# A change to a kernel

A Trainium2 kernel in Tile. Each change is traced through the code before it is run; then its result is given, and at the end why.

## The inputs

From the reference program:

~~~python
D_MODEL = 1024
BATCH = 1
SEQ = 256
DEPTH = 2
HEAD_DIM = 64
BRANCH_WIDTH = 512
N_BRANCH = 4
SSM_HEADS = 8
SSM_HEAD_DIM = 64
SSM_INNER = SSM_HEADS * SSM_HEAD_DIM
SSM_GROUPS = 2
SSM_STATE = 128
SSM_CONV = 4
SSM_CHUNK = 256
SSM_CONV_CH = SSM_INNER + 2 * SSM_GROUPS * SSM_STATE
FOX_HEADS = 8
MOBA_HEADS = 8
MOBA_BLOCK = 256
MOBA_TOPK = 3
MOBA_Q_BLOCK = 64
DSA_HEADS = 8
IDX_HEADS = 4
IDX_DIM = 64
DSA_TOPK = 256
Q_BLOCK = 128
ROPE_THETA = 10000.0
FFN_HIDDEN = -(-8 * D_MODEL // (3 * 256)) * 256
EPS = 1e-6
IN_SPLITS = (
    SSM_INNER, SSM_INNER, SSM_GROUPS * SSM_STATE, SSM_GROUPS * SSM_STATE, SSM_HEADS,
    FOX_HEADS * HEAD_DIM, FOX_HEADS * HEAD_DIM, FOX_HEADS * HEAD_DIM, FOX_HEADS,
    MOBA_HEADS * HEAD_DIM, MOBA_HEADS * HEAD_DIM, MOBA_HEADS * HEAD_DIM,
    DSA_HEADS * HEAD_DIM, DSA_HEADS * HEAD_DIM, DSA_HEADS * HEAD_DIM,
    IDX_HEADS * IDX_DIM, IDX_DIM, IDX_HEADS,
)
D_IN = sum(IN_SPLITS)
CTX_LEN = 256
GRID_W = 64
A_HEADS = 4
def setup_inputs(seed=0):
    out = dict(first_inputs(seed))
    for name, value in second_inputs(seed + 1).items():
        if name != "x":
            out[name + "_2"] = value
    return out
def setup_inputs(seed=0):
    import zlib
    import numpy as np
    out = dict(_drawn_inputs(seed))
    spreads = {}
    factors = {'b_gate': 4.639,
     'norm1_g_2': 3.804,
     'ln_v_g_2': 6.679,
     'ln_v_b_2': 8.0,
     'b_s_2': 8.0,
     'q_norm_g_2': 8.0,
     'k_norm_g_2': 8.0,
     'lam_q1_2': 3.173,
     'lam_k1_2': 197.168,
     'lam_q2_2': 6.094,
     'lam_k2_2': 189.168,
     'subln_g_2': 5.692,
     'conv_b_2': 8.0,
     'ln_c_g_2': 8.0,
     'ln_c_b_2': 37.693,
     'ffn_conv_b_2': 8.0,
     'norm2_g_2': 3.944}
    for name, (base, spread) in spreads.items():
        noise = np.random.default_rng([zlib.crc32(name.encode()), seed]).standard_normal(out[name].shape)
        drawn = base * np.exp(spread * noise) if base else spread * noise
        out[name] = jnp.asarray(drawn.astype(out[name].dtype))
    for name, factor in factors.items():
        out[name] = (out[name] * factor).astype(out[name].dtype)
    return out
~~~

## The kernel

This version passes the check below. Parts that the changes do not touch are left out, as marked.

~~~python
import math
from contextlib import ExitStack, contextmanager
import numpy as np
import concourse.bass as bass
import concourse.tile as tile
from concourse import mybir
F32 = mybir.dt.float32
FR = mybir.dt.float32r
AF = mybir.ActivationFunctionType
ALU = mybir.AluOpType
AX = mybir.AxisListType
PSUM = bass.MemoryType.PSUM
D = 1024
T = 256
HID = 2816
NH = HID // 128
# ... lines 17 to 22 left out
UNIT = 1024
# ... lines 24 to 32 left out
def n_units(key, w, cols, kt, per):
    out = []
    for k0 in range(0, kt, per):
        out.append((key + (k0,), w, k0, min(per, kt - k0), cols))
    return out
def first_units(l):
# ... lines 39 to 41 left out
    for nm, c in (("dq", C_DQ), ("dk", C_DK), ("dv", C_DV), ("mq", C_MQ), ("mk", C_MK), ("mv", C_MV)):
        u += n_units((nm,), w, rng(c, 512), 8, 2)
    for nm, c in (("fq", C_FQ), ("fk", C_FK)):
        u += [((nm, m), w, 0, 8, rng(c + 128 * m, 128)) for m in range(4)]
# ... lines 46 to 53 left out
    u += n_units(("cvv",), ("w_in_2", 0), rng(B_VV, 512), 8, 2) if l else n_units(("ck",), ("w_in_2", 0), rng(B_K, 512), 8, 2)
    for m in range(NH):
        u.append((("g", m), ("w_ffn_in", l), 0, 8, rng(128 * m, 128)))
        u.append((("up", m), ("w_ffn_in", l), 0, 8, rng(HID + 128 * m, 128)))
    for s in range(2):
        u += n_units(("fo", s), ("w_ffn_out", l), rng(512 * s, 512), NH, 2)
    if l == 0:
        u += n_units(("cq",), ("w_in_2", 0), rng(B_Q, 512), 8, 2)
    return u
def second_units(l):
    w = ("w_in_2", l)
    u = []
    for m in range(2):
        u.append((("ca", m), w, 0, 8, rng(B_CA + 128 * m, 128)))
        u.append((("cg", m), w, 0, 8, rng(B_CG + 128 * m, 128)))
    for nm, c in (("k", B_K), ("q", B_Q), ("vv", B_VV)):
        u += n_units((nm,), w, rng(c, 512), 8, 2)
    u += n_units(("v",), w, rng(B_V, 256), 8, 4)
    u += [(("u", m), w, 0, 8, rng(B_U + 128 * m, 128)) for m in range(2)]
    for s, k0 in wo_order(l):
        u.append((("wo", s, k0), ("w_out_2", l), k0, 2, rng(512 * s, 512)))
    for part in ffn_parts(l):
        for m in part:
            u.append((("g", m), ("w_gate_2", l), 0, 8, rng(128 * m, 128)))
            u.append((("up", m), ("w_val_2", l), 0, 8, rng(128 * m, 128)))
        for s in range(2):
            for k0 in range(part[0], part[-1] + 1, 2):
                u.append((("fo", s, k0), ("w_down_2", l), k0, min(2, part[-1] + 1 - k0), rng(512 * s, 512)))
    return u
def wo_order(l):
    late = [(s, k) for s in range(2) for k in (2, 4)]
    early = [(s, k) for s in range(2) for k in (0, 6)]
    return early + late if l else early[:2] + late[:2] + early[2:] + late[2:]
def ffn_parts(l):
    return (range(0, 11), range(11, 22)) if l == 0 else (range(0, NH),)
def unit_size(u):
    return u[3] * len(u[4])
class Pack:
# ... lines 92 to 95 left out
    def add(self, name, width, fn):
        self.at[name] = (self.n, width)
        self.items.append((name, fn))
# ... lines 99 to 102 left out
    def fill(self, inp):
        out = np.empty((128, self.n), np.float32)
        for name, fn in self.items:
            o, w = self.at[name]
            out[:, o:o + w] = fn(inp)
# ... lines 108 to 124 left out
def second_params(l):
# ... lines 126 to 132 left out
    for nm in ("lam_q1", "lam_k1", "lam_q2", "lam_k2"):
        p.add(nm, 64, lambda i, nm=nm: bc(i[nm + "_2"][l]))
# ... lines 135 to 139 left out
    p.add("fconv_w", 66, lambda i: i["ffn_conv_w_2"][l].reshape(3, NH, 128).transpose(2, 1, 0).reshape(128, 66))
    p.add("fconv_b", NH, lambda i: cols_of(i["ffn_conv_b_2"][l]))
# ... lines 142 to 177 left out
class Stream:
    def __init__(self, k, layers, ahead=3):
        self.k = k
        self.units = []
        for dram, units in layers:
            o = 0
            for u in units:
                self.units.append((u[0], unit_size(u), dram, o))
# ... lines 186 to 189 left out
    def _load(self):
        i = self.loaded
        _, n, dram, o = self.units[i]
# ... lines 193 to 196 left out
    def _split(self):
        i = self.split
        while self.loaded < len(self.units) and self.loaded <= i + 2:
# ... lines 200 to 202 left out
        hi = self.k.wp.tile([128, UNIT], FR, tag="hi", name=f"hi_{i}", bufs=self.k.HL)
        lo = self.k.wp.tile([128, UNIT], FR, tag="lo", name=f"lo_{i}", bufs=self.k.HL)
        with self.k.behind(self.k.SB):
            nc.scalar.activation(hi[:, :n], raw[:, :n], AF.Copy)
        eng = nc.gpsimd if self.k.lo_pool and i % self.k.lo_pool == 0 else nc.vector
        with self.k.behind(self.k.SB):
            eng.tensor_sub(lo[:, :n], raw[:, :n], hi[:, :n].bitcast(F32))
        self.parts[i] = (hi, lo)
        self.split += 1
    def pre(self, n=None):
        goal = min(len(self.units), self.used + (self.ahead if n is None else n))
        while self.split < goal:
            self._split()
    def next(self, key, hold=False):
        i = self.used
        assert self.units[i][0] == key, (self.units[i][0], key)
        self.pre(1)
        if not hold:
            self.pre()
        self.used += 1
        return self.parts.pop(i)
class Kern:
    RAW = 5
    GAP = 0
    MPOOL = (1,)
    BRF = 0
    WOSIDE = 2
# ... lines 230 to 235 stand in the diff
    SIDE2 = 5
    WM_AHEAD = 2
    HL = 3
    NSLOT = 20
    TMP = {256: 7, 576: 2, 512: 8}
    def __init__(self, nc, tc, ctx, dr, stop=None):
        self.nc, self.tc, self.dr = nc, tc, dr
        self.stop = stop
        e = ctx.enter_context
        self.cp = e(tc.tile_pool(name="const", bufs=1))
        self.wp = e(tc.tile_pool(name="wts", bufs=4))
        self.sp = e(tc.tile_pool(name="slots", bufs=self.NSLOT))
        self.tp = e(tc.tile_pool(name="tmp", bufs=3))
        self.mp = e(tc.tile_pool(name="psmm", bufs=4, space=PSUM))
        self.ap = e(tc.tile_pool(name="psax", bufs=4, space=PSUM))
        self.dp = e(tc.tile_pool(name="scratch", bufs=1, space=bass.MemoryType.DRAM))
        self.x = self.cp.tile([128, 2, D], F32, name="x")
        self.xc = self.cp.tile([128, 2, D], F32, name="xc")
        self.ident = self.cp.tile([128, 128], F32, name="ident")
        for h in range(2):
            for t in range(2):
                sl = slice(512 * h, 512 * h + 512)
                nc.sync.dma_start(self.x[:, t, sl], dr["x"][128 * t:128 * t + 128, sl])
        nc.sync.dma_start(self.ident, dr["ident"])
        self.ones = self.cp.tile([128, 1], F32, name="ones")
        nc.gpsimd.memset(self.ones, 1.0)
        self.nh = self.cp.tile([128, 1], F32, name="neghalf")
        nc.gpsimd.memset(self.nh, -0.5)
        self.par = {}
        self.uid = 0
# ... lines 266 to 272 stand in the diff
    @contextmanager
    def behind(self, on=True):
        with ExitStack() as es:
            for i in self.front if on else ():
                es.enter_context(self.tc.issue_after(i))
            yield
    def nm(self, s):
        self.uid += 1
        return f"{s}_{self.uid}"
    def slot(self, name, dtype=F32):
        return self.sp.tile([128, 1024], dtype, tag="s", name=self.nm(name))
    def tmp(self, name, n, dtype=F32, bufs=3):
        size = 512 if n == 384 else n
        return self.tp.tile([128, n], dtype, tag=f"t{size}", name=self.nm(name), bufs=self.TMP[size])
    def junk(self):
        return self.tp.tile([128, 512], mybir.dt.bfloat16, tag="t256", name=self.nm("junk"), bufs=self.TMP[256])
    def small(self, name, n, bufs=4):
        return self.tp.tile([128, n], F32, tag=f"m_{name}", name=self.nm(name), bufs=bufs)
    def mm_ps(self):
        return self.mp.tile([128, 512], F32, tag="mm", name=self.nm("mm"))
    def ax_ps(self):
        return self.ap.tile([128, 512], F32, tag="ax", name=self.nm("ax"))
    def row(self, name, l):
        t = self.tp.tile([128, D], F32, tag="row", name=self.nm("row"), bufs=2)
        self.nc.sync.dma_start(t, self.dr["rows"][ROW_AT[(name, l)]:ROW_AT[(name, l)] + 1, :].to_broadcast([128, D]))
        return t
    def params(self, which, l):
        p = first_params(l) if which == "f" else second_params(l)
        t = self.tp.tile([128, p.n], F32, tag="par" + which, name=self.nm("par"), bufs=1)
# ... lines 302 to 307 left out
    def split_ps(self, src, hi, lo, scale=None):
        nc = self.nc
        if scale is None:
            nc.scalar.activation(hi, src, AF.Copy)
            nc.vector.tensor_sub(lo, src, hi.bitcast(F32))
        else:
            nc.scalar.activation(hi, src, AF.Copy, scale=scale)
            nc.vector.scalar_tensor_tensor(lo, src, scale, hi.bitcast(F32), op0=ALU.mult, op1=ALU.subtract)
# ... lines 316 to 322 left out
    def norm_acts(self, ntok):
        per = 1024 // ntok
        out = []
        for _ in range(8 // per):
            hi, lo = self.slot("hThi", FR), self.slot("hTlo", FR)
            for k in range(per):
                o = slice(ntok * k, ntok * k + ntok)
                out.append((hi[:, o], lo[:, o]))
        return out
    def norm_T(self, x, q4, acts, tok0, gain, shift=None):
        with self.tc.high_priority(offset=self.HP if tok0 == 0 else self.GHP[1]):
            self.norm_T_body(x, q4, acts, tok0, gain, shift)
    def norm_T_body(self, x, q4, acts, tok0, gain, shift):
        nc = self.nc
        rs = self.inv_rms(q4)
        dg = self.tmp("dg", 256)
        nc.vector.tensor_mul(dg.rearrange("p (t c) -> p t c", t=2), self.ident[:, None, :].to_broadcast([128, 2, 128]),
                             rs[:, :, None].to_broadcast([128, 2, 128]))
        for kp in range(4):
# ... lines 342 to 347 left out
            for kk in range(2):
                k = 2 * kp + kk
                src = ps[:, 256 * kk:256 * kk + 256]
                hi, lo = (a[:, tok0:tok0 + 256] for a in acts[k])
                g = gain[:, k:k + 1]
                if shift is None:
                    a = nc.scalar.activation(hi, src, AF.Copy, scale=g)
                    b = nc.vector.scalar_tensor_tensor(lo, src, g, hi.bitcast(F32), op0=ALU.mult, op1=ALU.subtract)
                else:
                    v = self.tmp("nv", 256)
                    a = nc.scalar.activation(v, src, AF.Identity, scale=g, bias=shift[:, k:k + 1])
                    nc.vector.tensor_copy(hi, v)
                    b = nc.vector.tensor_sub(lo, v, hi.bitcast(F32))
                if k == self.FRONT:
                    self.front = [a.ins, b.ins]
    def run_side(self, n=1):
        for lane in self.lanes:
            for _ in range(n):
                while lane:
                    try:
                        next(lane[0])
                        break
                    except StopIteration:
                        lane.pop(0)
    def drain_side(self):
        while any(self.lanes):
            self.run_side()
    def finish(self, gen):
        while any(gen in lane for lane in self.lanes):
            self.run_side()
    def fill(self, n):
        for _ in range(n):
            self.filled += 1
            with self.behind():
                if self.filler is not None and next(self.filler, "end") == "end":
# ... lines 383 to 389 left out
    def proj_T(self, key, ps, acts, nk=8, width=128, m=0, part=None):
        hi, lo = self.st.next(key) if part is None else part
        for k in range(nk):
            o = k * width + 128 * m
            self.mm3(ps, (hi[:, o:o + 128], lo[:, o:o + 128]), acts[k], k == 0, k == nk - 1)
    def proj_T_held(self, keys, pss, acts, order):
        parts = [self.st.next(key, hold=True) for key in keys]
        for g in order:
            o = slice(256 * g, 256 * g + 256)
            sub = [(a[:, o], b[:, o]) for a, b in acts]
            for part, ps in zip(parts, pss):
                self.proj_T(None, ps[:, o], sub, part=part)
    def proj_N(self, key, acts, width, k0=0, per=2, side=1, kbs=None, ps=None, last=True, held=0):
        nt = acts[0][0].shape[-1] // 128
        first = ps is None
        ps = ps or [self.mm_ps() for _ in range(nt)]
        nk = len(acts)
        kbs = list(kbs or range(0, nk, per))
        def some(part, kb, ts):
            hi, lo = part
            for t in ts:
                tt = slice(128 * t, 128 * t + 128)
                for k in range(kb, min(nk, kb + per)):
                    o = (k - kb) * width
                    ah, al = acts[k]
                    self.mm3(ps[t][:, :width], (ah[:, tt], al[:, tt]), (hi[:, o:o + width], lo[:, o:o + width]),
                             first and k == kbs[0], last and k == min(nk, kbs[-1] + per) - 1)
        for kb in kbs[:len(kbs) - held]:
            some(self.st.next(key + (k0 + kb,)), kb, range(nt))
            self.run_side(side)
        if held:
            parts = [(self.st.next(key + (k0 + kb,), hold=True), kb) for kb in kbs[-held:]]
            for t in range(0, nt, nt // 2):
                for part, kb in parts:
                    some(part, kb, range(t, t + nt // 2))
        return ps
    def rope_nat(self, ps, dst, heads, cos, sin, halves):
        nc = self.nc
        w = heads * 64
        a = self.tmp("ra", 512)
# ... lines 430 to 433 left out
        b = self.tmp("rb", 512)
# ... lines 435 to 455 left out
    def post_norm(self, x, key, acts, gain):
# ... lines 457 to 459 left out
        for s in range(2):
            sl = slice(512 * s, 512 * s + 512)
            ps = self.proj_N(key(s), acts, 512)
# ... lines 463 to 466 left out
            for t in range(2):
                yg[s, t] = self.tmp("yg", 512)
                nc.vector.tensor_mul(yg[s, t], ps[t], gain[:, sl])
        self.fill(self.GAP)
        for s, t in ((0, 0), (0, 1), (1, 0), (1, 1)):
          with self.tc.high_priority(offset=self.HP):
            sl = slice(512 * s, 512 * s + 512)
# ... lines 474 to 486 left out
    def first_layer(self, x, x4, l, done=None):
        nc = self.nc
        P = self.params("f", l)
        hT = self.norm_acts(256)
        self.norm_T(x, x4, hT, 0, P["norm_mix_pre"])
        if done is not None:
# ... lines 493 to 503 left out
        causal = self.cst["causal"]
        rope = self.cst["rope"].rearrange("p (n t d) -> p n t d", n=4, t=2)
        hb = self.small("hb", 32, bufs=2)
        nc.vector.tensor_scalar(hb, P["b_gate"], 0.5, None, op0=ALU.mult)
        lane = self.lanes[0]
        ps = self.proj_N(("idx",), hT, 340, per=3)
        inat, wi, v16 = [], [], self.small("v16", 32, bufs=2)
        for t in range(2):
            n = self.tmp("inat", 384, bufs=2)
            self.rope_nat(ps[t], n[:, :320], 5, rope[:, 0, t], rope[:, 1, t], 1)
            nc.gpsimd.tensor_copy(n[:, 320:384], n[:, 256:320])
            w = self.small("wi", 4)
            nc.vector.tensor_scalar(w, ps[t][:, 320:324], 0.5, None, op0=ALU.mult)
            nc.vector.tensor_add(v16[:, 16 * t:16 * t + 16], ps[t][:, 324:340], P["dtff_b"])
            inat.append(n)
            wi.append(w)
        sel = self.small("sel", 384, bufs=1)
        g_idx = self.dsa_index(inat, wi, sel)
        lane.append(g_idx)
        g_small = self.small_scan(P, v16)
        lane.append(g_small)
        def natural(key):
            ps = self.proj_N((key,), hT, 512)
            v = self.slot(key)
            for t in range(2):
                nc.scalar.activation(v[:, 512 * t:512 * t + 512], ps[t], AF.Copy)
            return v
        def roped(key, scaled):
            ps = self.proj_N((key,), hT, 512)
            nat = self.slot(key + "n")
            for t in range(2):
                self.rope_nat(ps[t], nat[:, 512 * t:512 * t + 512], 8, rope[:, 2 * scaled, t], rope[:, 2 * scaled + 1, t], 1)
            return [nat[:, :512], nat[:, 512:]]
        def direct(key, scale):
            o = self.slot(key)
            for m in range(0, 4, 2):
                ps = self.mm_ps()
                for j in range(2):
                    self.proj_T((key, m + j), ps[:, 256 * j:256 * j + 256], hT)
                    self.run_side()
                nc.scalar.activation(o[:, 256 * m:256 * m + 512], ps, AF.Copy, scale=scale)
            return o
        ys = {}
        for n, (a, b, c) in ((3, ("dq", "dk", "dv")), (2, ("mq", "mk", "mv"))):
            qn = roped(a, 1)
            kn = roped(b, 0)
            qT, kT = self.slot(a), self.slot(b)
            self.transpose_to(qn, qT, 4)
            v = natural(c)
            self.transpose_to(kn, kT, 4)
            if n == 3:
                self.finish(g_idx)
            y = self.slot("y")
            m = sel if n == 3 else causal
            g = self.causal_attn(qT, kT, v, lambda h, m=m: (m[:, :128], [(m[:, 128:384],)]), y)
            lane.append(g)
            ys[n] = (y, g)
        qT = direct("fq", -0.125)
        kT = direct("fk", 1.0)
        v = natural("fv")
        self.finish(g_small)
        y = self.slot("y")
        g = self.fox(qT, kT, v, y)
        lane.append(g)
        ys[1] = (y, g)
        xbc = [self.slot("xbc") for _ in range(2)]
        for m in range(8):
# ... lines 571 to 573 left out
            self.proj_T(("xbc", m), u, hT)
# ... lines 575 to 581 left out
            self.run_side()
        zt = self.slot("z")
        for m in range(4):
            if m % 2 == 0:
                ps = self.mm_ps()
            self.proj_T(("z", m), ps[:, 256 * (m % 2):256 * (m % 2) + 256], hT)
            if m % 2:
                th = self.tmp("ra", 512)
                nc.scalar.activation(th, ps, AF.Tanh, scale=0.5)
                nc.vector.scalar_tensor_tensor(zt[:, 256 * (m - 1):256 * (m + 1)], th, 1.0, ps, op0=ALU.add, op1=ALU.mult)
            self.run_side()
        y = self.slot("y")
        g = self.ssm(P, xbc, zt, y)
        lane.append(g)
        ys[0] = (y, g)
        mg = [self.slot("mg") for _ in range(2)]
        for n in (3, 2, 1, 0):
            y, g = ys.pop(n)
            gt = [self.slot("gt") for _ in range(2)]
            for m in range(8):
# ... lines 602 to 604 left out
                self.proj_T(("gate", n, m), p, hT)
                nc.scalar.activation(gt[m // 4][:, 256 * (m % 4):256 * (m % 4) + 256], p, AF.Tanh, scale=0.5,
                                     bias=hb[:, 8 * n + m:8 * n + m + 1])
                self.run_side(2)
                if l == 0 and m % 2:
                    self.fill(1)
                if m == 6:
                    self.finish(g)
                    yh, yl = self.slot("yh", FR), self.slot("yl", FR)
                    for i in range(2):
                        o = slice(512 * i, 512 * i + 512)
                        self.split_ps(y[:, o], yh[:, o], yl[:, o])
            acts = [(yh[:, 256 * k:256 * k + 256], yl[:, 256 * k:256 * k + 256]) for k in range(4)]
            for m in range(4):
                ps = self.mm_ps()
                part = self.st.next(("br", n, m))
                for j in range(2):
                    self.proj_T(None, ps[:, 256 * j:256 * j + 256], acts, nk=4, width=256, m=j, part=part)
                o = slice(512 * (m % 2), 512 * (m % 2) + 512)
# ... lines 624 to 626 left out
                else:
                    t2 = self.tmp("ra", 512)
                    nc.vector.scalar_tensor_tensor(t2, gg, 1.0, ps, op0=ALU.add, op1=ALU.mult)
                    nc.gpsimd.tensor_add(dst, dst, t2)
                self.run_side(2)
                self.fill(self.BRF)
        self.drain_side()
        acts = []
        for i in range(2):
            hi, lo = self.slot("mh", FR), self.slot("ml", FR)
            for j in range(2):
                o = slice(512 * j, 512 * j + 512)
                self.split_ps(mg[i][:, o], hi[:, o], lo[:, o], 0.5)
            acts += [(hi[:, 256 * k:256 * k + 256], lo[:, 256 * k:256 * k + 256]) for k in range(4)]
        self.ctx_norm(256)
        x4 = self.post_norm(x, lambda s: ("wo", s), acts, g_post)
        done = self.ctx_proj(("ck", "cvv")[l])
        if self.stop == ("f", l, "mix"):
            return x4, done
        hT = self.norm_acts(256)
# ... lines 647 to 659 stand in the diff
        done = {}
        if ntok == 512 and part[0] == 0:
            done = {("g", 0): self.mm_ps(), ("up", 0): self.mm_ps(), ("g", 1): self.mm_ps()}
            self.proj_T_held(list(done), list(done.values()), hT, (0, 1))
        for i, m in enumerate(part):
            if i % per == 0:
                hi, lo = self.slot("hh", FR), self.slot("hl", FR)
            pg = done.get(("g", m)) or self.mm_ps()
            pu = done.get(("up", m)) or (pg[:, 256:] if ntok == 256 else self.mm_ps())
            pg = pg[:, :ntok]
            if ("g", m) not in done:
                self.proj_T(("g", m), pg, hT)
            if ("up", m) not in done:
                self.proj_T(("up", m), pu, hT)
# ... lines 674 to 680 stand in the diff
        nc = self.nc
        gh, th, tt = self.tmp("gh", 256), self.tmp("th", 256), self.tmp("tt", 256)
        nc.scalar.activation(gh, pg, AF.Copy, scale=0.5)
        nc.scalar.activation(th, pg, AF.Tanh, scale=0.5)
        nc.vector.scalar_tensor_tensor(tt, th, 1.0, pu, op0=ALU.add, op1=ALU.mult)
        self.hid_split(tt, gh, hi, lo)
    def hid_split(self, tt, gh, hi, lo):
        nc = self.nc
        nc.gpsimd.tensor_mul(tt, tt, gh)
        nc.scalar.activation(hi, tt, AF.Copy)
        nc.gpsimd.tensor_sub(lo, tt, hi.bitcast(F32))
    def dsa_index(self, inat, wi, sel):
        nc = self.nc
        qk = self.slot("iqk")
        self.transpose_to([inat[0], inat[1]], qk, 3)
        yield
        work = []
        for t in range(2):
            w = 128 * (t + 1)
            rl = self.slot("rl")
# ... lines 701 to 708 left out
            acc = self.tmp("isc", 256)
# ... lines 710 to 716 left out
            work.append(acc[:, :w])
# ... lines 718 to 724 left out
        for t, o in ((0, slice(0, 128)), (1, slice(128, 384))):
# ... lines 726 to 728 left out
    def causal_attn(self, qT, kT, v, mask, y):
        nc = self.nc
        pe = {}
        def score(h):
            i, p0 = h // 2, 64 * (h % 2)
            ps = self.ax_ps()
            q = qT[p0:p0 + 64, 256 * i:256 * i + 256]
            k = kT[p0:p0 + 64, 256 * i:256 * i + 256]
            nc.tensor.matmul(ps[:, 0:128], q[:, :128], k[:, :128], start=True, stop=True)
            nc.tensor.matmul(ps[:, 128:384], q[:, 128:], k, start=True, stop=True)
            sm = self.tmp("sm", 384)
# ... lines 740 to 752 left out
            p = self.tmp("p", 384)
            for t, o in ((0, slice(0, 128)), (1, slice(128, 384))):
                nc.scalar.activation(p[:, o], sm[:, o], AF.Exp, scale=-1.0, bias=mx[:, t:t + 1], accum_out=sums[:, t:t + 1])
            nc.vector.reciprocal(rc, sums)
            for t, o in ((0, slice(0, 128)), (1, slice(128, 384))):
                nc.vector.tensor_scalar(p[:, o], p[:, o], rc[:, t:t + 1], None, op0=ALU.mult)
            pe[h] = p
        def trans(h):
# ... lines 761 to 765 left out
            pt = self.tmp("pt", 384, bufs=4)
            nc.scalar.activation(pt, ps[:, :384], AF.Copy)
            pe[h] = pt
        def pv(i):
# ... lines 770 to 781 left out
            o = slice(256 * i, 256 * i + 256)
# ... lines 783 to 794 left out
    def small_scan(self, P, v16):
        nc = self.nc
        n = 32
        s = lambda nm: self.small(nm, n, bufs=1)
# ... lines 799 to 815 left out
        self.dt8 = self.cp.tile([128, 16], F32, tag="dt8", name=self.nm("dt8"), bufs=2)
        vals = self.cp.tile([128, 32], F32, tag="vals", name=self.nm("vals"), bufs=2)
# ... lines 818 to 830 left out
        cs = self.tmp("cs", 256)[:16, :]
        nc.vector.tensor_copy(cs, ps[:16, :256])
        csd = self.dp.tile([16, 256], F32, tag="csd", name=self.nm("csd"), bufs=2)
# ... lines 834 to 839 left out
        self.nacs = self.cp.tile([128, 32], F32, tag="nacs", name=self.nm("nacs"), bufs=2)
        nc.vector.tensor_scalar(self.nacs, ps[:, :32], -1.0, None, op0=ALU.mult)
        yield
    def bcast_cs(self, r0):
        nc = self.nc
        out = []
        for half in range(2):
            b = self.slot("bc")
# ... lines 848 to 850 left out
            out.append(b)
        return out
    def diag(self, bcs, sign, fill):
        nc = self.nc
        out = []
        for b in bcs:
            d = self.slot("dg")
# ... lines 858 to 861 left out
            out.append(d)
        return out
    def fox(self, qT, kT, v, y):
# ... lines 865 to 871 left out
        yield from self.causal_attn(qT, kT, v, mask, y)
    def ssm(self, P, xbc, zt, ysb):
# ... lines 874 to 877 left out
        for i in range(2):
            th = self.slot("th")
# ... lines 880 to 885 left out
        xdt = self.slot("xdt")
# ... lines 887 to 894 left out
        for g in range(2):
# ... lines 896 to 911 left out
            for i in range(2):
# ... lines 913 to 921 left out
                o = slice(256 * m, 256 * m + 256)
# ... lines 923 to 925 left out
        sq = self.slot("sq")
# ... lines 927 to 940 left out
        for m in range(4):
            o = slice(256 * m, 256 * m + 256)
# ... lines 943 to 946 left out
    def mods(self, l):
# ... lines 948 to 957 left out
        md = self.dp.tile([2, 2, D], F32, tag="md", name=self.nm("md"), bufs=2)
# ... lines 959 to 961 left out
        def load():
            r, h, k = units[len(loaded)]
            wm = self.wp.tile([128, UNIT], F32, tag="raw", name=f"wm{l}_{r}_{h}_{k}", bufs=self.RAW)
            nc.sync.dma_start(wm, dr["w_mod"][l, r, h, k // 2])
            loaded.append(wm)
        for i, (r, h, k0) in enumerate(units):
            nw = 2 if l == 0 or r < 2 else 1
            while len(loaded) <= min(47, i + self.WM_AHEAD):
                load()
            if h == 0 and k0 == 0:
                col = self.cp.tile([128, 2, 8], F32, tag=f"mcol{r}", name=self.nm("mcol"), bufs=2)
                self.mcol[l, r] = col
            if k0 == 0:
                acc = self.tp.tile([128, 1024], F32, tag="macc", name=self.nm("macc"), bufs=1)
# ... lines 976 to 990 left out
            for which in range(nw):
# ... lines 992 to 994 left out
                o = slice(4 * h, 4 * h + 4)
# ... lines 996 to 1000 left out
    def mod_row(self, l, which, i):
        t = self.tp.tile([128, D], F32, tag="row", name=self.nm("mrow"), bufs=2)
# ... lines 1003 to 1008 left out
    def second_setup(self, l):
        nc = self.nc
        P = self.params("s", l)
        self.P2 = P
        ax = self.cst["axial"].rearrange("p (n t d) -> p n t d", n=2, t=2)
        for nm, sc in (("q", -0.125), ("k", 1.0)):
            g = P[nm + "_norm_g"]
            gs = self.small(nm + "g", 64, bufs=1)
            nc.vector.tensor_scalar(gs, g, sc, None, op0=ALU.mult)
            P[nm + "gs"] = gs
            tabs = self.tp.tile([128, 256], F32, tag=nm + "tab", name=self.nm("tab"), bufs=1)
# ... lines 1020 to 1027 left out
            P[nm + "tab"] = t4
# ... lines 1029 to 1049 left out
    def head_norm(self, P, nm, g, p):
# ... lines 1051 to 1054 left out
        sq, ss = self.tmp("ra", 512), self.small("ss", 8)
        nc.scalar.activation(sq, p, AF.Square)
        n = self.tmp("xn", 512)
        n3 = n.rearrange("p (h d) -> p h d", d=64)
        if g == 0:
            self.rope_nat(p, n, 8, P[nm + "tab"][:, 0, t], P[nm + "tab"][:, 1, t], 2)
        else:
            nc.vector.tensor_mul(n3, p.rearrange("p (h d) -> p h d", d=64),
                                 P[nm + "gs"][:, None, :].to_broadcast([128, 8, 64]))
# ... lines 1064 to 1067 left out
    def qk_heads(self, P, nm, acts, dsts):
        ps = self.proj_N((nm,), acts, 512)
        for g, dst in enumerate(dsts):
            nat = [self.head_norm(P, nm, g, ps[2 * g + t] if g else (ps[t], t)) for t in range(2)]
            self.late.append(lambda nat=nat, dst=dst: self.transpose_to(nat, dst, 4))
    def run_late(self):
        for f in self.late:
            f()
        self.late = []
    def gelu2(self, dst, ps):
        nc = self.nc
        n = ps.shape[-1]
        sq = self.tmp("gsq", n)
# ... lines 1081 to 1084 left out
    def diff_attn(self, P, qT, keys, acts, goal):
# ... lines 1086 to 1088 left out
        def score(h, t):
            pr = []
            sums, rc = self.small("sums", 2), self.small("rc", 2)
            for m in range(2):
                ps = self.ax_ps()
                for j, (kT, _) in enumerate(keys):
                    nc.tensor.matmul(ps[:, 256 * j:256 * j + 256],
                                     qT[64 * m:64 * m + 64, 256 * h + 128 * t:256 * h + 128 * t + 128],
                                     kT[64 * m:64 * m + 64, 256 * h:256 * h + 256], start=True, stop=True)
                mx = self.small("mx1", 1, bufs=6)
                nc.vector.tensor_reduce(mx, ps[:, :W], axis=AX.X, op=ALU.min)
                p = self.tmp("dp", 512, bufs=4)
                nc.scalar.activation(p[:, :W], ps[:, :W], AF.Exp, scale=-1.0, bias=mx, accum_out=sums[:, m:m + 1])
                pr.append(p)
# ... lines 1103 to 1107 left out
        def trans(a):
# ... lines 1109 to 1111 left out
            at = self.tmp("at", 512)
# ... lines 1113 to 1117 left out
                v = keys[k // 2][1]
                nc.tensor.matmul(po[:, 128 * h:128 * h + 128], at[:, 128 * k:128 * k + 128],
                                 v[:, 512 * (k % 2) + 128 * h:512 * (k % 2) + 128 * h + 128], start=k == 0, stop=k == n - 1)
        def sumsq(po, h, s4):
            sq = self.tmp("osq", 256)
            o = slice(128 * h, 128 * h + 128)
            nc.vector.tensor_scalar(sq[:, :128], po[:, o], LIM, -LIM, op0=ALU.min, op1=ALU.max)
            nc.scalar.activation(sq[:, 128:], sq[:, :128], AF.Square, scale=1.0 / 32, accum_out=s4[:, h:h + 1])
        def subln(po, s4):
            on, r4 = self.tmp("on", 512), self.small("or4", 4)
            nc.vector.tensor_scalar(r4, s4, OVER, EPS / 8, op0=ALU.min, op1=ALU.add)
            nc.gpsimd.tensor_tensor(r4, r4, self.nh.to_broadcast([128, 4]), op=ALU.pow)
            nc.vector.scalar_tensor_tensor(r4, s4, OVER, r4, op0=ALU.is_lt, op1=ALU.mult)
            nc.vector.tensor_mul(on.rearrange("p (h d) -> p h d", d=128), po.rearrange("p (h d) -> p h d", d=128),
                                 r4[:, :, None].to_broadcast([128, 4, 128]))
            return on
        def finish(on, t):
            ps = self.ax_ps()
# ... lines 1136 to 1149 stand in the diff
                if ph == 0:
                    po, s4 = self.ax_ps(), self.small("os4", 4)
                at = trans(pa)
                yield
                pv(po, ph, at)
                sumsq(po, ph, s4)
                if ph == 3:
                    late = (subln(po, s4), pt)
                yield
            if late is not None and h == 1:
                finish(*late)
                late = None
            if t is not None:
                prev = (t, h, a)
        if goal:
            self.tails.append(None)
# ... lines 1166 to 1177 stand in the diff
        j = self.tmp("lj", 256)
        nc.scalar.activation(j, src, AF.Copy, accum_out=sm[:, 0:1])
        nc.vector.tensor_scalar(sm[:, 0:1], sm[:, 0:1], -1.0 / 256, None, op0=ALU.mult)
        nc.scalar.activation(dst, src, AF.Identity, bias=sm[:, 0:1])
        nc.scalar.activation(j, dst, AF.Square, accum_out=sm[:, 1:2])
        self.rstd(rs, sm[:, 1:2], 1.0 / 256, eps)
        return rs
    def gmlp(self, P, acts, out):
        nc = self.nc
        ntok = acts[0][0].shape[-1]
        nt = ntok // 128
        ps = self.proj_N(("v",), acts, 256, per=4, side=self.SIDE2)
        vb = []
        for t in range(nt):
            z, v = self.tmp("gz", 256), self.tmp("gv", 256)
            self.gelu2(z, ps[t][:, :256])
            rs = self.layer_norm(z, v, 4.0 * EPS)
            nc.vector.scalar_tensor_tensor(v, v, rs, P["ln_v_g"], op0=ALU.mult, op1=ALU.mult)
            nc.vector.tensor_add(v, v, P["ln_v_b"])
            vb.append(v)
        us = []
        for m in range(2):
            pu = self.mm_ps()
            u = self.tmp("gu", 512)
            self.proj_T(("u", m), pu[:, :ntok], acts)
            self.gelu2(u[:, :ntok], pu[:, :ntok])
            us.append(u)
            self.run_side(self.SIDE2)
        for i in range(2):
# ... lines 1207 to 1212 left out
            ga = self.tmp("ga", 512)
# ... lines 1214 to 1216 left out
            self.split_ps(ga[:, :ntok], *out[i], scale=0.5)
    def conformer(self, P, acts, out):
        nc = self.nc
        ng = acts[0][0].shape[-1] // 256
# ... lines 1221 to 1223 left out
        if ng == 2:
            done = {("ca", 0): self.mm_ps(), ("cg", 0): self.mm_ps(), ("ca", 1): self.mm_ps()}
            self.proj_T_held(list(done), list(done.values()), acts, (1, 0))
        def proj(key):
            ps = done.get(key)
            if ps is None:
                ps = self.mm_ps()
                self.proj_T(key, ps[:, :w], acts)
                self.run_side()
            return ps
        for m in range(2):
            pa, pg = proj(("ca", m)), proj(("cg", m))
            yp, th = self.tmp("yp", 576), self.tmp("cth", 512)
            nc.gpsimd.memset(yp, 0.0)
            nc.scalar.activation(th[:, :w], pg[:, :w], AF.Tanh, scale=0.5)
            y3 = yp.rearrange("p (g c) -> p g c", g=2)
            nc.vector.scalar_tensor_tensor(y3[:, :ng, 15:271], th[:, :w].rearrange("p (g c) -> p g c", g=ng), 1.0,
                                           pa[:, :w].rearrange("p (g c) -> p g c", g=ng), op0=ALU.add, op1=ALU.mult)
            cv = self.tmp("cv", 512)
            cvs.append(cv)
            g = self.conv_taps(P, m, y3[:, :ng], cv[:, :w].rearrange("p (g c) -> p g c", g=ng))
            gens.append(g)
            self.lanes[1 + m].append(g)
        tail = self.conformer_tail(P, gens, cvs, ng, out)
        self.lanes[3].append(tail)
        return tail
    def conv_taps(self, P, m, y, c):
        nc, hw = self.nc, P["hconv"]
        nc.scalar.activation(c, y[:, :, 0:256], AF.Identity, scale=hw[:, 31 * m:31 * m + 1], bias=P["conv_b"][:, m:m + 1])
        ng = y.shape[1]
# ... lines 1254 to 1266 stand in the diff
        while any(g in lane for g in gens for lane in self.lanes):
            yield
        for g in range(ng):
            ps = self.ax_ps()
            for t in range(2):
                for m in range(2):
                    nc.tensor.transpose(ps[:, 256 * t + 128 * m:256 * t + 128 * m + 128],
                                        cvs[m][:, 256 * g + 128 * t:256 * g + 128 * t + 128], self.ident)
            cn = self.tmp("cn", 512)
            for t in range(2):
                c = cn[:, 256 * t:256 * t + 256]
                rs = self.layer_norm(ps[:, 256 * t:256 * t + 256], c)
                nc.vector.tensor_scalar(c, c, rs, None, op0=ALU.mult)
            yield
            ps = self.ax_ps()
            for m in range(2):
                for t in range(2):
# ... lines 1284 to 1286 left out
            for m in range(2):
# ... lines 1288 to 1290 left out
                th = self.tmp("cth", 256)
                nc.scalar.activation(th, c, AF.Tanh, scale=0.5)
                nc.vector.scalar_tensor_tensor(c, th, 1.0, c, op0=ALU.add, op1=ALU.mult)
                hi, lo = (a[:, 256 * g:256 * g + 256] for a in out[6 + m])
                self.split_ps(c, hi, lo, scale=0.5)
            yield
    def convffn_unit(self, P):
        nc = self.nc
        def fn(m, pg, pu, hi, lo):
            w, b = P["hfw"], P["hfb"]
            n = pg.shape[-1]
            gh, th = self.tmp("gh", n), self.tmp("th", n)
# ... lines 1303 to 1308 left out
            self.hid_split(th, gh, hi, lo)
        return fn
    def gated_add(self, xs, key, acts, gates, k0=0, sums=True, out=None, pss=None):
        nc = self.nc
        x4 = [self.small("x4", 4) for _ in xs] if sums else None
        for s in range(2):
            sl = slice(512 * s, 512 * s + 512)
            ps = self.proj_N(key(s), acts, 512, k0=k0, held=self.HELD if s and sums else 0) if pss is None else pss(s)
            for g, x in enumerate(xs):
                for t in range(2):
                  with self.tc.high_priority(offset=self.GHP[g]):
                    y = self.tmp("xn", 512)
# ... lines 1321 to 1324 left out
                    if out is not None:
                        nc.sync.dma_start(out[128 * t:128 * t + 128, sl], x[:, t, sl])
        return x4
    def ctx_norm(self, ntok):
        if self.P2 is None:
# ... lines 1330 to 1332 left out
        gain, shift = self.mod_cols(0, 1, 0, self.P2["norm1_g"])
        self.norm_T(self.xc, self.xc4, self.ctx_acts, ntok - 256, gain, shift)
    def ctx_proj(self, key):
        nc = self.nc
        ps = self.proj_N((key,), self.ctx_acts, 512)
        d = self.dp.tile([128, 1024], F32, tag=key, name=self.nm(key), bufs=1)
        self.ctx_out[key] = d
        def keep(i, fn):
            o = self.tmp("keep", 512)
            fn(o)
            nc.gpsimd.dma_start(d[:, 512 * i:512 * i + 512], o)
        def done():
            if key == "cvv":
                for t in range(2):
                    keep(t, lambda o, t=t: nc.scalar.activation(o, ps[t], AF.Copy))
            else:
                nat = [self.head_norm(self.P2, key[1:], 1, ps[t]) for t in range(2)]
                def later():
                    for i in range(2):
# ... lines 1352 to 1357 stand in the diff
        return t
    def second_layer(self, xs, x4, l, out=None):
        P = self.P2 if l == 0 else self.second_setup(l)
        ng = 2 if l == 0 else 1
        ntok = 256 * ng
        if l == 0:
            hT = hkv = self.ctx_acts
            todo = (0,)
        else:
            hkv = self.norm_acts(512)
            hT = [(a[:, :256], b[:, :256]) for a, b in hkv]
            todo = (0, 1)
        for g in todo:
            gain, shift = self.mod_cols(l, g, 0, P["norm1_g"])
            self.norm_T(xs[g], x4[g], hkv, 256 * g, gain, shift)
        per = 1024 // ntok
        yhl = [(self.slot("yh", FR), self.slot("yl", FR)) for _ in range(8 // per)]
# ... lines 1375 to 1388 stand in the diff
        n = 1 if l == 0 else 2
        for i in range(n):
            kT[i], v[i] = self.slot("k"), self.slot("vv")
        qT[0] = self.slot("q")
        lat = [(a[:, :256], b[:, :256]) for a, b in hT]
# ... lines 1394 to 1402 stand in the diff
            self.nc.scalar.activation(v[i // 2][:, 512 * (i % 2):512 * (i % 2) + 512], ps[i], AF.Copy)
        self.v_ready = True
        self.gmlp(P, hT, acts)
        self.lo_pool = 0
        self.finish(cg)
        pss = [None, None]
        def wo(i):
            s, k = wo_order(l)[i]
            n = sum(1 for a, _ in wo_order(l)[:i] if a == s)
            pss[s] = self.proj_N(("wo", s), acts, 512, kbs=(k,), ps=pss[s], last=n == 3, side=self.WOSIDE)
        early = 4 if l else 2
        while len(self.tails) < 1:
            self.run_side()
        for i in range(early):
            wo(i)
        self.tails.append(None)
        self.drain_side()
        done = [early]
        def slab(s):
            if s and not l:
                wo(done[0])
                return self.proj_N(("wo", 1), acts, 512, kbs=[k for _, k in wo_order(l)[5:]], ps=pss[1], held=3)
            while done[0] < 8 and (s == 1 or done[0] < (6 if l else 4)):
# ... lines 1426 to 1429 left out
        x4 = self.gated_add(xs[:ng], None, acts, gates, pss=slab)
        if self.stop is not None and self.stop == ("s", l, self.stop[2], "mix"):
            return x4
        hT = self.norm_acts(ntok)
        for g in range(ng):
            gain, shift = self.mod_cols(l, g, 1, P["norm2_g"])
            self.norm_T(xs[g], x4[g], hT, 256 * g, gain, shift)
        gates = [self.mod_row(l, g, 1) for g in range(ng)]
        parts = ffn_parts(l)
        for part in parts:
            hid = self.ffn_in(hT, part, self.convffn_unit(P))
            x4 = self.gated_add(xs[:ng], lambda s: ("fo", s), hid, gates, k0=part[0], sums=part is parts[-1] and l == 0, out=out)
        return x4
    def build(self, out):
# ... lines 1444 to 1454 left out
        for l in range(2):
            x4, done = self.first_layer(x, x4, l, done)
            if stop is not None and stop[:2] == ("f", l):
                return dump(x)
        x4 = [x4, None]
        for l in range(2):
            while self.filled < 48 * (l + 1):
                self.fill(1)
            x4 = self.second_layer([x, xc], x4, l, out if l == 1 and stop is None else None)
def pack_stream(inp, units):
# ... lines 1465 to 1467 left out
    for _, w, k0, nk, cols in units:
# ... lines 1469 to 1509 left out
~~~

## The check

Each version is built for the chip and then run in the instruction-level simulator with its race detector on. The run must end, and the outputs must be finite and agree with the reference within bounds. A version can fail by a data race, a semaphore race, a deadlock, NaN or inf, wrong values, a read of memory that it has not written, or a refusal by the build. The simulator fills memory that was never written with NaN and refuses most reads of bytes that still belong to an earlier tile. Tile gives a tile its slot at its first write; tiles of one tag take their slots in the order in which the code first writes them, while other ready work may be reordered; a deadlock over slots is found when the kernel is built. The race detector takes semaphore waits and drains, with what follows from them, as order. Queue order serves between TensorE's matmuls and transposes, except in the row-tile case below; on another engine it does not order a compute instruction's write after an earlier compute instruction's read, whatever the distance. It also counts as data races, when nothing orders them, two engines on one PSUM bank and 32-partition quadrant, reads included; two matmuls from different row tiles of one tiling mode into one bank and quadrant; and two Pool instructions in which different Q7 cores both read or both write the same 16 partitions, the cores being counted from each operand's start partition. A wait on an engine's compute instruction covers its earlier compute instructions. Most reads of SBUF or PSUM bytes last written under another tensor's name are refused, padding included.

## Change 1, to the kernel above

~~~diff
--- before.py
+++ after.py
@@ -230,6 +230,8 @@
     POOL_TAPS = 15
     HP = 300
     HELD = 3
+    KEEP = False
+    TSTEP = 3
     SB = False
     FRONT = 7
     GHP = (300, 0)
@@ -266,7 +268,7 @@
         self.lanes = [[] for _ in range(5)]
         self.lo_pool = 0
         self.front = []
-        self.P2, self.late, self.ctx_out = None, [], {}
+        self.P2, self.late, self.ctx_out, self.tails = None, [], {}, []
         self.filler, self.filled = None, 0
         layers = [(dr[f"w_f{l}"], first_units(l)) for l in range(2)] + [(dr[f"w_s{l}"], second_units(l)) for l in range(2)]
         self.st = Stream(self, layers)
@@ -647,13 +649,16 @@
         self.norm_T(x, x4, hT, 0, P["norm_ffn_pre"])
         with self.behind():
             done()
-        hid = self.ffn_in(hT, range(NH), self.swiglu_unit)
+        if l:
+            self.lanes[0].append(self.ctx_attn())
+        hid = self.ffn_in(hT, range(NH), self.swiglu_unit, side=2 if l else 1)
         self.run_late()
+        self.drain_side()
         if l:
             self.ctx_norm(512)
         x4 = self.post_norm(x, lambda s: ("fo", s), hid, g_fpost)
         return x4, None if l else self.ctx_proj("cq")
-    def ffn_in(self, hT, part, fn):
+    def ffn_in(self, hT, part, fn, side=1):
         ntok = hT[0][0].shape[-1]
         per = 1024 // ntok
         hid, hi, lo = [], None, None
@@ -674,7 +679,7 @@
             o = slice(ntok * (i % per), ntok * (i % per) + ntok)
             fn(m, pg, pu, hi[:, o], lo[:, o])
             hid.append((hi[:, o], lo[:, o]))
-            self.run_side()
+            self.run_side(side)
             self.fill(ntok // 256)
         return hid
     def swiglu_unit(self, m, pg, pu, hi, lo):
@@ -1136,14 +1141,18 @@
             for h in range(4):
                 nc.tensor.transpose(ps[:, 128 * h:128 * h + 128], on[:, 128 * h:128 * h + 128], self.ident)
             nc.scalar.activation(yo[t], ps, AF.Copy, scale=P["sg"])
-        yo = [self.tmp("yo", 512) for _ in range(2)]
+        if acts is None:
+            y = self.slot("yo")
+            yo = [y[:, :512], y[:, 512:]]
+        else:
+            yo = [self.tmp("yo", 512) for _ in range(2)]
         units = [(t, h) for t in range(2) for h in range(4)]
         po, prev, late = None, None, None
         for t, h in units + [(None, None)]:
             if t is not None:
                 a = score(h, t)
                 yield
-            while not self.v_ready:
+            while goal and not self.v_ready:
                 yield
             if prev is not None:
                 pt, ph, pa = prev
@@ -1166,12 +1175,17 @@
         while len(self.tails) < goal:
             yield
         finish(*late)
+        if acts is None:
+            self.spill("cy", y)
+            return
         for h in range(4):
             hi, lo = acts[2 + h]
-            for t in range(2):
-                o = slice(128 * t, 128 * t + 128)
-                self.split_ps(yo[t][:, 128 * h:128 * h + 128], hi[:, o], lo[:, o])
+            self.put_heads(yo, h, hi, lo)
         yield
+    def put_heads(self, yo, h, hi, lo):
+        for t in range(2):
+            o = slice(128 * t, 128 * t + 128)
+            self.split_ps(yo[t][:, 128 * h:128 * h + 128], hi[:, o], lo[:, o])
     def layer_norm(self, src, dst, eps=EPS):
         nc = self.nc
         sm, rs = self.small("lsum", 2), self.small("lrs", 1)
@@ -1254,13 +1268,15 @@
         for j in range(1, 31):
             wj = hw[:, 31 * m + j:31 * m + j + 1]
             if m == 0 or j > self.POOL_TAPS:
-                nc.vector.scalar_tensor_tensor(c, y[:, :, j:j + 256], wj, c, op0=ALU.mult, op1=ALU.add)
+                i = nc.vector.scalar_tensor_tensor(c, y[:, :, j:j + 256], wj, c, op0=ALU.mult, op1=ALU.add)
+                if self.KEEP:
+                    self.tc.keep_in_program_order(i)
             else:
                 t = self.tmp("tap", 256 * ng)
                 t3 = t.rearrange("p (g c) -> p g c", g=ng)
                 nc.scalar.activation(t3, y[:, :, j:j + 256], AF.Copy, scale=wj)
                 nc.gpsimd.tensor_add(c, c, t3)
-            if j % 3 == 0:
+            if j % self.TSTEP == 0:
                 yield
     def conformer_tail(self, P, gens, cvs, ng, out):
         nc = self.nc
@@ -1352,6 +1368,13 @@
                         keep(i, lambda o: self.transpose_to([n[:, 256 * i:256 * i + 256] for n in nat], o, 2))
                 self.late.append(later)
         return done
+    def spill(self, key, t):
+        d = self.dp.tile([128, 1024], F32, tag=key, name=self.nm(key), bufs=1)
+        self.ctx_out[key] = d
+        self.nc.gpsimd.dma_start(d, t)
+    def ctx_attn(self):
+        kT, qT, v = (self.ctx_load(k) for k in ("ck", "cq", "cvv"))
+        return self.diff_attn(self.P2, qT, [(kT, v)], None, 0)
     def ctx_load(self, key):
         t = self.slot(key)
         self.nc.sync.dma_start(t, self.ctx_out[key])
@@ -1375,14 +1398,9 @@
         acts = [tuple(y[:, ntok * (k % per):ntok * (k % per) + ntok] for y in yhl[k // per]) for k in range(8)]
         self.lo_pool = 3
         sub = lambda g: [tuple(a[:, 256 * g:256 * g + 256] for a in act) for act in acts]
-        self.v_ready = l == 0
+        self.v_ready = False
         self.tails = []
         kT, qT, v = ([None, None] for _ in range(3))
-        cattn = None
-        if l == 0:
-            kT[1], qT[1], v[1] = (self.ctx_load(k) for k in ("ck", "cq", "cvv"))
-            cattn = self.diff_attn(P, qT[1], [(kT[1], v[1])], sub(1), 0)
-            self.lanes[4].append(cattn)
         cg = self.conformer(P, hT, acts)
         if l == 0:
             hkv = [(a[:, :256], b[:, :256]) for a, b in hkv]
@@ -1394,9 +1412,10 @@
         self.qk_heads(P, "k", hkv, kT[:n])
         self.qk_heads(P, "q", lat, qT[:1])
         self.run_late()
-        if cattn is not None:
-            self.finish(cattn)
-        self.v_ready = False
+        if l == 0:
+            kT[1], v[1], y = (self.ctx_load(k) for k in ("ck", "cvv", "cy"))
+            for h in range(4):
+                self.put_heads([y[:, :512], y[:, 512:]], h, *sub(1)[2 + h])
         self.lanes[0].append(self.diff_attn(P, qT[0], [(kT[g], v[g]) for g in range(2)], sub(0), 2))
         ps = self.proj_N(("vv",), hkv, 512)
         for i in range(2 * n):
~~~

### Trace

1. The hunks in order.
- Constants: `KEEP = False`, `TSTEP = 3`.
- `__init__`: `self.tails` starts as `[]`.
- `first_layer`: for l = 1, `ctx_attn()` is put on lane 0 before `ffn_in`, with `side=2`. `drain_side()` follows `run_late()`.
- `ffn_in`: new argument `side`, default 1.
- `diff_attn`: with `acts is None`, the output goes to one slot `y` (tag "s"). The wait becomes `while goal and not self.v_ready`. The end calls `spill("cy", y)` and returns.
- `put_heads`: the old split loop, factored out.
- `conv_taps`: optional `keep_in_program_order`, and the yield at `j % self.TSTEP`.
- `spill`, `ctx_attn`: new DRAM tile "cy" [128, 1024], and three loads.
- `second_layer`: the context attention and its finish are removed. Loads of "ck", "cvv" and "cy" and four `put_heads` calls are added.

2. Constants and conv taps. `KEEP` is False, so the new builder call is never reached. `j % 3` and `j % self.TSTEP` yield at the same j = 3, 6, ..., 30. The name `i` is not used otherwise in the printed loop. Closed.

3. Generator control. Goal is 0, so `while goal and not self.v_ready` is false without reading `v_ready`, which may not exist yet in the first layer. `if goal: self.tails.append(None)` is skipped. `len(self.tails) < 0` is false, and `tails` exists through the new initialiser. `return` inside a generator ends it, and `run_side` catches StopIteration.
- First trip (0,0): score, yield, no prev.
- Trip (0,1): `po` and `s4` are taken for ph = 0.
- Trip (1,0): ph = 3, so `late = (subln, 0)`.
- Trip (1,1): `h == 1`, so finish writes `yo[0]` = `y[:, :512]`.
- Trip (None,None): ph = 3 gives `late` for t = 1. The final `finish(*late)` writes `y[:, 512:]`.

All 1024 columns are therefore written before `spill`. Lines 1086 to 1088 of the prologue are left out; whether they touch `acts` cannot be read.

4. Who writes the three loaded DRAM tiles?
- "ck": `ctx_proj` at l = 0 leaves a `later` closure in `self.late`. The l = 0 `self.run_late()` after `ffn_in` writes the tile, well before l = 1.
- "cvv": at l = 1 `done()` runs inside `with self.behind():` and issues `keep` for both t. The line directly after it builds `ctx_attn()`, so the writer is traced first.
- "cq": the l = 0 return value is handed to `first_layer` at l = 1 as `done`, and `if done is not None:` guards its call near the start. The call only queues `later`; the DRAM write comes at a `run_late`. The printed `run_late` of l = 1 stands after `ffn_in`, which is after the new load.

Could the load then read an unwritten tile? The deciding lines 493 to 503 begin in the block of that `if` and are left out. A `run_late` there would close the question; without one, the "cq" load reads memory never written. The printed lines do not settle it. One bearing fact: without it, two `xn` tiles of the eight in `t512` would stay held through every rope, attention and gate stage of l = 1. That makes an early call likely but does not prove it.

5. Slots, tag "s", 20 of them, in the l = 1 feed-forward. `norm_acts(256)` takes 2 pairs = 4. `range(NH)` with per = 4 takes 6 pairs = 12. `kT, qT, v` take 3 and `y` takes 1. The sum is 20.
- Is `ctx_acts` also live? At l = 1 its last reader is the "cvv" projection, issued before the feed-forward, so a 256-token set would be released.
- At l = 0 that set, 4 slots, lives until "cq": 4 + 4 + 12 = 20, which agrees with the passing limit. A permanent 8-slot set would give 24 there, so the set is evidently made anew per call, although its line is left out.
- After `drain_side()`, `kT`, `qT`, `v` and `y` have their last readers traced, and hT is finished. `ctx_norm(512)` needs 8 beside 12 of hid: 20 again.

The new drain stands before that allocation, so no cycle follows.

6. Slots in `second_layer`, l = 0. hT takes 8. `kT[0]` and `qT[0]` make 10. The new loads make 13, and `put_heads` first-writes pairs 1 and 2, giving 17. The conformer pair gives 19. `v[0]` makes 20 even with `y` counted, and `y` is released after its four heads. The gMLP pair is written after the "u" projections, the last readers of hT. It fits.

7. Temporaries and PSUM in the new overlap. The attention uses `dp`, `at` and `on` from `t512` (8) and `osq` from `t256` (7). The swiglu unit uses only `t256`: `gh`, `th`, `tt`. The `cvv` keeps are two `t512` tiles, emitted first and read by DMAs that wait on nothing later.
- Each `t256` tile has its readers emitted before the next yield, so rotation cannot close on itself.
- PSUM: attention lives in "ax", 4 banks, holding `po` while score and transpose tiles pass through. The feed-forward uses "mm", 4 banks. Two live tiles do not share a bank, so step order between TensorE and the readers is Tile's to place.

The filler's own PSUM lines are left out. The printed gate loop already interleaves `fill(1)` with lanes running `causal_attn`.

8. Spill and reload. `spill` issues from GpSimd and `ctx_load` from sync. The Trainium skill's DMA page says that queue placement is not a substitute for a wait on the first DMA's completion semaphore when a DMA reads what an earlier one wrote. The DRAM tile is a pool tile, so Tile records the write and the read and places that wait. Is `ctx_out["cy"]` set in time? `drain_side()` in `first_layer` l = 1 runs the generator to its end, so the key exists before `second_layer`. The DMAs are same-dtype F32, between SBUF and DRAM, legal on their queues. Tag "cy" has one allocation.

9. Parameters and values. `ctx_attn` uses `self.P2`. `ctx_norm(256)` at l = 0 finds `P2 is None` first, and `second_layer` l = 0 uses the same `self.P2`, so the lambdas and `sg` are those of layer 0. `ck`, `cq` and `cvv` are the same data as before. The halves match: `yo[t][:, 128*h:...]` reads `y[:, 512*t + 128*h ...]`. `sub(1)[2 + h]` unpacks to hi and lo of the context half, as the old loop did. In `put_heads` the SBUF source goes through `activation`, then `tensor_sub` with both inputs starting at partition 0, one quadrant. No hang form arises.

10. The removed block: `finish(cattn)` and the lane 4 entry go together. `v_ready = False` is now set before the conformer, and the only remaining attention in that layer has goal 2 and waits until `self.v_ready = True` after "vv". `len(self.tails) < 1` is met by its own append. No wait lost its producer.

11. Weighing. Slot totals reach 20 of 20 but not beyond, control flow ends, and the spill is complete and ordered. The riskiest access is the early load of "cq", whose write hangs on a `run_late` in left-out lines. If it is missing, the first failure is a read of never-written DRAM. No printed line shows a fault, and the exact slot budget suggests the move was laid out with its producers in place. The forecast is a pass, with that doubt kept.

Verdict before the run: it passes the check (chance of passing: 72 in 100).

### Result

The version produced NaN or inf.

~~~text
NonfiniteError: cq_680_7003 has 131072 nan elements, 100%
~~~

## Trying a fix

Step 4 found it: `cq_680_7003` with 131072 = 128 × 1024 NaN elements is the whole "cq" read by `ctx_attn()` before its queued `later` wrote anything. A repair must run `self.run_late()` before the loads; at the append suffices, since `done()` precedes it.

~~~diff
--- before.py
+++ after.py
@@ -651,4 +651,5 @@
             done()
         if l:
+            self.run_late()
             self.lanes[0].append(self.ctx_attn())
         hid = self.ffn_in(hT, range(NH), self.swiglu_unit, side=2 if l else 1)
~~~

The queued closures now write both halves of "cq" before its load is traced, so Tile orders the load behind them. Two `keep` tiles are added near the "cvv" ones, while the two held `xn` tiles are freed earlier. Slots of tag "s" stay at 20 of 20 at the end of the feed-forward and in the next layer. That tight count, and a fault hidden behind the NaN, are the remaining risks; a pass is likely. Chance of passing: 84 in 100.

The patched version passed the check.

The run confirms that flushing the queue before `ctx_attn()` is enough; the patched version was not run on a chip. The patch cures the fault and keeps the attention's overlap with `ffn_in`, but moves the "cq" transposes ahead of it. The printed `done()` beside the append only writes "cvv"; the call that queues "cq" is in left-out lines. The flush could also stand earlier, for example before `qT = direct("fq", -0.125)`, if the left-out call that queues "cq" comes before it; that placement was not run.

## Why change 1 failed

Tile orders accesses as traced, so a load cannot wait for a write traced after it; the code's trace order and the check's NaN fill decide the case. Before the change the load stood in `second_layer`, after the `run_late` that follows `ffn_in`. On a chip (not run) the load would return whatever the scratch DRAM held, so attention would be wrong.

The trace in hindsight. Step 4 found the place but then leaned towards an earlier call, arguing that two `xn` tiles of eight held for long make one "likely". That does not follow: holding two leaves six slots to rotate, and the kernel before the change needed only a write before `second_layer`, which the printed call gave. The patched version passes with a flush just before the append.

Step 9 is false where it says `ck`, `cq` and `cvv` "are the same data as before"; for "cq" the load comes before the data. Step 11 read an exact slot budget as evidence that producers were in place, though slot counts say nothing about write order. It named the right hazard, as a never-written read; the check reported it as NaN.

To carry over. When a change moves a load of a scratch DRAM tile earlier, find the call that really emits the tile's write; if the write is queued in a closure, the flush of that queue must be traced before the load.
